# A change to a kernel

A Trainium2 kernel in raw Bass. Each change is traced through the code before it is run; then its result is given, and at the end why.

## The inputs

From the reference program:

~~~python
D_MODEL = 1024
BATCH = 1
SEQ = 256
DEPTH = 2
MIX = D_MODEL
A_WIDTH = MIX // 2
M_WIDTH = MIX - A_WIDTH
A_HEADS = 4
A_DH = A_WIDTH // (2 * A_HEADS)
A_DV = 2 * A_DH
M_HEADS = 4
M_DH = M_WIDTH // M_HEADS
CONV_K = 4
CHUNK = 64
Q_BLOCK = 128
N_BUCKETS = 32
MAX_DIST = 128
D_FF = (7 * D_MODEL) // 2
N_EXPERTS = 8
TOP_K = 2
EPS = 1e-6
IN_SIZES = (A_WIDTH, A_WIDTH, A_WIDTH, M_WIDTH, M_WIDTH, M_WIDTH, M_WIDTH, M_HEADS, M_HEADS)
IN_W = sum(IN_SIZES)
IN_SPLITS = tuple(int(s) for s in np.cumsum(IN_SIZES)[:-1])
kernel_name = "hymba_diffattn_mlstm_moe_trunk"
F32 = jnp.float32
_drawn_inputs = setup_inputs
def setup_inputs(seed: int = 0) -> dict:
    key = jax.random.key(seed)
    ks = jax.random.split(key, 24)
    n_dense = (DEPTH + 1) // 2
    n_moe = DEPTH // 2
    D = D_MODEL
    nrm = jax.random.normal
    gate_b = jnp.stack([
        0.1 * nrm(ks[8], (DEPTH, M_HEADS), F32),
        jnp.linspace(3.0, 6.0, M_HEADS, dtype=F32)[None, :] + 0.1 * nrm(ks[9], (DEPTH, M_HEADS), F32),
    ], axis=1)
    return {
        "x": nrm(ks[0], (BATCH, SEQ, D), F32),
        "c": nrm(ks[1], (BATCH, D), F32),
        "rel_bias": 0.5 * nrm(ks[2], (N_BUCKETS, A_HEADS), F32),
        "ada_w": 0.5 * D ** -0.5 * nrm(ks[3], (DEPTH, D, 6 * D), F32),
        "ada_b": 0.02 * nrm(ks[4], (DEPTH, 6 * D), F32),
        "norm_g": 1.0 + 0.05 * nrm(ks[5], (DEPTH, 4, D), F32),
        "w_in": D ** -0.5 * nrm(ks[6], (DEPTH, D, IN_W), F32),
        "gate_b": gate_b,
        "conv_w": CONV_K ** -0.5 * nrm(ks[10], (DEPTH, CONV_K, 2 * M_WIDTH), F32),
        "conv_b": 0.02 * nrm(ks[11], (DEPTH, 2 * M_WIDTH), F32),
        "lam_vec": 0.1 * nrm(ks[12], (DEPTH, 4, A_DH), F32),
        "attn_norm_g": 1.0 + 0.05 * nrm(ks[13], (DEPTH, A_DV), F32),
        "mlstm_norm_g": 1.0 + 0.05 * nrm(ks[14], (DEPTH, M_WIDTH), F32),
        "w_out": MIX ** -0.5 * nrm(ks[15], (DEPTH, MIX, D), F32),
        "ffn_w1": D ** -0.5 * nrm(ks[16], (n_dense, D, D_FF), F32),
        "ffn_w3": D ** -0.5 * nrm(ks[17], (n_dense, D, D_FF), F32),
        "ffn_w2": D_FF ** -0.5 * nrm(ks[18], (n_dense, D_FF, D), F32),
        "router_w": D ** -0.5 * nrm(ks[19], (n_moe, D, N_EXPERTS), F32),
        "moe_w1": D ** -0.5 * nrm(ks[20], (n_moe, N_EXPERTS, D, D_FF), F32),
        "moe_w3": D ** -0.5 * nrm(ks[21], (n_moe, N_EXPERTS, D, D_FF), F32),
        "moe_w2": D_FF ** -0.5 * nrm(ks[22], (n_moe, N_EXPERTS, D_FF, D), F32),
    }
def setup_inputs(seed=0):
    import zlib
    import numpy as np
    out = dict(_drawn_inputs(seed))
    spreads = {}
    factors = {'conv_b': 5.485}
    for name, (base, spread) in spreads.items():
        noise = np.random.default_rng([zlib.crc32(name.encode()), seed]).standard_normal(out[name].shape)
        drawn = base * np.exp(spread * noise) if base else spread * noise
        out[name] = jnp.asarray(drawn.astype(out[name].dtype))
    for name, factor in factors.items():
        out[name] = (out[name] * factor).astype(out[name].dtype)
    return out
~~~

## The kernel

This version passes the check below. Parts that the changes do not touch are left out, as marked.

~~~python
import math
from contextlib import ExitStack
import numpy as np
import concourse.bass as bass
from concourse import mybir
F32 = mybir.dt.float32
F32R = mybir.dt.float32r
I32 = mybir.dt.int32
U32 = mybir.dt.uint32
ACT = mybir.ActivationFunctionType
ALU = mybir.AluOpType
AX = mybir.AxisListType.X
P = 128
S = 256
NT = S // P
D = 1024
# ... lines 17 to 22 left out
NC = 512
# ... lines 24 to 31 left out
GROUPS = [("gate", 0), ("up", 0)]
for _c in range(1, NCH):
    GROUPS += [("gate", _c), ("up", _c), ("down", _c - 1)]
GROUPS += [("down", NCH - 1)]
PASS_Q = 4 * len(GROUPS)
LAST_Q = {g: 4 * i + 3 for i, g in enumerate(GROUPS)}
assert PASS_Q % MOE_RAW == 0 and PASS_Q % SPLIT == 0
def turn_after(c, blocks):
    if c == 0:
        return LAST_Q[("gate", 1)]
    return LAST_Q[("down", c - 1)] - (2 if blocks == 1 else 0)
W_IN = [("mq", 1536), ("mk", 2048), ("mv", 2560), ("mo", 3072), ("aq", 0), ("ak", 512), ("av", 1024)]
# ... lines 44 to 49 left out
ADA_ORDER = [0, 1, 2, 3, 4, 7, 8, 9, 6, 5]
ADA_EARLY = 5
LATE_ADA = [(0, 10), (0, 11)] + [(1, n) for n in range(12)]
# ... lines 53 to 58 stand in the diff
        for q in range(4):
            yield ("ada", 0, n), q
    for l in range(L):
# ... lines 62 to 69 left out
        if l == 0:
            for i in range(len(GROUPS)):
                p = ("ada", *next(late)) if i in LATE_BESIDE else None
                for q in range(4):
                    yield ("ffn", 0, i), q
                    if p is not None:
                        yield p, q
PLAN = list(plan())
RAW_AT, SPLIT_AT = {}, {}
for _p, _q in PLAN:
    RAW_AT[_p, _q] = len(RAW_AT)
    if _p[0] != "ada":
        SPLIT_AT[_p, _q] = len(SPLIT_AT)
# ... lines 83 to 106 left out
def trunk(nc, x, c, rel_bias, ada_w, ada_b, norm_g, w_in, gate_b, conv_w, conv_b, lam_vec, attn_norm_g,
          mlstm_norm_g, w_out, ffn_w1, ffn_w3, ffn_w2, router_w, moe_w1, moe_w3, moe_w2, tables, out):
    with ExitStack() as ctx:
# ... lines 110 to 112 left out
        def sem(name):
            if name not in sems:
                sems[name] = ctx.enter_context(nc.semaphore(name))
            return sems[name]
# ... lines 117 to 123 left out
        xs = sb("xs", [P, NT, D])
        xn = sb("xn", [P, NT, D])
        K = sb("K", [P, 1536])
        grow = sb("grow", [P, 3, D])
# ... lines 128 to 140 left out
        small = sb("small", [P, 64])
        att = sb("att", [P, H, 8])
        area = sb("area", [P, 13568])
        ident, negm, before, iota, ones = (K[:, i * P:(i + 1) * P] for i in range(5))
# ... lines 145 to 169 left out
        acc1 = part(0, len(LATE_ADA), NC)
        pool_w = part(11264, 2, NC)
        ytmp0 = part(6144, D)
        ytmp1 = part(8192, D)
# ... lines 174 to 179 left out
        y_sb = part(0, NT, D)
        ye_sb = part(2048, D)
# ... lines 182 to 200 left out
        PS = ctx.enter_context(nc.psum_tensor("PS", [P, 8, 512], F32))
        scratch = nc.dram_tensor("bias_rows_dram", [H, P, 384], F32)
        def source(p, q):
# ... lines 204 to 206 left out
            if kind == "in":
                at = W_IN[n][1]
# ... lines 209 to 212 left out
        def hidden_source(w1, w3, w2, n, q):
            what, ch = GROUPS[n]
# ... lines 215 to 227 left out
        class Pass:
            def __init__(self, blocks, chunks_before, e=None, round_=0):
                self.blocks, self.e, self.round = blocks, e, round_
                self.chunks_before = chunks_before
            def _v(self, base, per):
                base += per * NE * self.round
                return base if self.e is None else self.e * per + base
            def raw(self, q):
                if self.e is None:
                    return RAW_AT[("ffn", 0, q // 4), q % 4] + 1
                return self._v(RAW_MOE + q + 1, PASS_Q)
            def moe_loaded(self, q):
                return self._v(16 * (q // MOE_RAW + 1), 16 * PASS_Q // MOE_RAW)
            def split(self, q):
                if self.e is None:
                    return SPLIT_AT[("ffn", 0, q // 4), q % 4] + 1
                return self._v(SPLIT_MOE + q + 1, PASS_Q)
            def split_static(self, q):
                return (SPLIT_AT[("ffn", 0, 0), 0] if self.e is None else SPLIT_MOE) + q
            def chunk(self, ch):
# ... lines 248 to 253 stand in the diff
            def gate_bank(self, b):
                return b if self.blocks == 2 else 0
            def up_bank(self, b):
                return 2 + b if self.blocks == 2 else 1
            def turn_bank(self, b):
                return 2 + b if self.blocks == 2 else 7
        dense = Pass(NT, 0)
# ... lines 261 to 268 left out
        def _(sync):
            for r, (p, q) in enumerate(PLAN):
                if r >= RAW:
                    sync.wait_ge(sem("raw_used"), r - RAW + 1)
                wide = p[0] == "ffn" and GROUPS[p[2]][0] == "down"
                sync.dma_start(raw_slot(r, wide), source(p, q)).then_inc(sem(f"raw_loaded{r % RAW}"), 16)
            def expert_load(e, q, free):
                w1, w3, w2 = (w[0, bass.ds(e, 1)].rearrange("o a b -> (o a) b") for w in (moe_w1, moe_w3, moe_w2))
                what = GROUPS[q // 4][0]
                dst = moe_slot(q) if what == "down" else moe_slot(q).rearrange("p (k n) -> p k n", k=2)
                sync.wait_ge(sem("raw_used"), free)
                sync.dma_start(dst, hidden_source(w1, w3, w2, q // 4, q % 4)
                               ).then_inc(sem(f"moe_loaded{q % MOE_RAW}"), 16)
            def moe_round(r):
                base = RAW_MOE + r * NE * PASS_Q
                for q in range(MOE_RAW):
                    if r == 0 and q < RAW:
                        free = RAW_MOE - (RAW_MOE - 1 - q) % RAW
                    elif r == 0:
                        if q == RAW:
                            sync.wait_ge(sem("hT_lo_done"), TURNS)
# ... lines 290 to 305 left out
            for i in range(NT):
                sync.wait_ge(sem("x_final"), i + 1)
                sync.dma_start(out[0, i * P:(i + 1) * P, :], xs[:, i, :]).then_inc(sem("out_stored"), 16)
            sync.wait_ge(sem("out_stored"), 16 * NT)
        @block.gpsimd
        def _(pool):
# ... lines 312 to 317 left out
            def gate_row_loads(l, sub, g, n):
                at = (2 + 3 * sub) * D
                pool.dma_start(grow[:, g, :], ada_b[l, at:at + D].partition_broadcast(P)
                               ).then_inc(sem(f"grow_loaded{2 * l + sub}"), 16)
                pool.dma_start(ngb[:, n, :], norm_g[l, 1 + 2 * sub, :].partition_broadcast(P)
                               ).then_inc(sem(f"grow_loaded{2 * l + sub}"), 16)
# ... lines 324 to 329 left out
            def ada_sums(first, last):
                for i in range(first * KT, last * KT):
# ... lines 332 to 334 left out
                    if k == 0:
                        nc.gpsimd.tensor_scalar(acc, row, cact[:, k:k + 1], None, ALU.mult).then_inc(sem("pool_scaled"), 1)
                        pool.wait_ge(sem("pool_scaled"), i + 1)
                    else:
                        nc.gpsimd.tensor_scalar(row, row, cact[:, k:k + 1], None, ALU.mult).then_inc(sem("pool_scaled"), 1)
                        pool.wait_ge(sem("pool_scaled"), i + 1)
                        nc.gpsimd.tensor_tensor(acc, acc, row, ALU.add).then_inc(sem("pool_added"), 1)
# ... lines 342 to 357 left out
            pool.wait_ge(sem("x_added"), 2)
# ... lines 359 to 361 left out
            pool.wait_ge(sem("hT_lo_done"), 12)
# ... lines 363 to 366 left out
        def _(act):
# ... lines 368 to 377 left out
            ):
                n = src.shape[0]
                act.dma_start(tabs[at:at + n, t, :], src).then_inc(sem("rows_loaded"), 16)
            for i in range(NT):
                act.dma_start(xs[:, i, :], x[0, i * P:(i + 1) * P, :]).then_inc(sem(f"x_loaded{i}"), 16)
            done = [0]
            def after(ins):
                done[0] += 1
                ins.then_inc(sem("act_step"), 1)
                act.wait_ge(sem("act_step"), done[0])
            def hi_quarter(src, w, w_free):
                if w_free is not None:
                    act.wait_ge(sem("w_used"), w_free)
                nc.scalar.activation(w_hi[:, w % SPLIT, :], src, ACT.Copy).then_inc(sem("hi_ready"), 1)
            def plan_quarter(p, q):
                w = SPLIT_AT[p, q]
                r = RAW_AT[p, q]
                act.wait_ge(sem(f"raw_loaded{r % RAW}"), 16 * (r // RAW + 1))
                hi_quarter(raw[:, r % RAW, :], w, w - SPLIT + 1 if w >= SPLIT else None)
            def ahead(p):
                for q in range(AHEAD):
                    plan_quarter(p, q)
# ... lines 400 to 412 stand in the diff
                    act.wait_ge(sem(taken[0]), taken[1])
                for b in range(4):
                    turns[0] += 1
                    t = turns[0]
                    act.wait_ge(sem("turned"), t)
                    if t > 2:
                        act.wait_ge(sem("hT_lo_done"), t - 2)
# ... lines 420 to 425 left out
                                         ACT.Copy).then_inc(sem("hT_hi_done"), 1)
# ... lines 427 to 433 stand in the diff
            act.wait_ge(sem("bias_rows"), 1)
            nc.scalar.activation(brows, PS[:, 0:4, 0:384], ACT.Copy).then_inc(sem("bias_rows_copied"), 1)
            act.wait_ge(sem("lam_sums"), 1)
            nc.scalar.activation(lamc[:, 0:4], small[:, 8:12], ACT.Exp).then_inc(sem("lam_exp"), 1)
            def evacuate(l, n):
                name = W_IN[n][0]
                b = 2 * (n % 2)
                act.wait_ge(sem("w_used"), SPLIT_AT[("in", l, n), 3] + 1)
# ... lines 442 to 445 left out
                elif name == "ak":
# ... lines 447 to 470 left out
            def mixer(l):
# ... lines 472 to 487 left out
                for h in range(H + 2):
                    if h < H:
# ... lines 490 to 493 left out
                        for cc in range(2):
                            for i in range(NT):
                                o, w = (0, P) if i == 0 else (P, S)
                                at = 2 * cc + i
                                ins = nc.scalar.activation(
                                    pr[:, h % 2, cc, o:o + w], PS[:, score_bank(h) + cc, o:o + w], ACT.Exp,
                                    bias=att[:, h, at:at + 1], accum_out=att[:, h, 4 + at:5 + at])
# ... lines 501 to 507 left out
                    if h == H:
                        act.wait_ge(sem("head_squares"), l + 1)
                        roots[0] += 1
                        root(mroot, msq, roots[0], 1.0 / P)
                    if h >= 2:
                        g = h - 2
                        act.wait_ge(sem("head_mixed"), H * l + g + 1)
                        for i in range(NT):
                            after(nc.scalar.activation(sqh, xn[:, i, g * P:(g + 1) * P], ACT.Square,
                                                       accum_out=small[:, 16 + 4 * i + g:17 + 4 * i + g]))
                roots[0] += 1
                root(small[:, 24:32], small[:, 16:24], roots[0], 1.0 / P)
                split_turned(lambda k: mixA[:, k:k + 1], lambda k: 0.0)
# ... lines 521 to 532 stand in the diff
                for ch in range(NCH):
                    if q == LAST_Q[("gate", ch)] + SPLIT:
                        act.wait_ge(sem("w_used"), ps.split(LAST_Q[("gate", ch)]))
                        for b in range(ps.blocks):
                            ins = nc.scalar.activation(hidden[:, b, :], PS[:, ps.gate_bank(b), :], ACT.Silu)
                        ins.then_inc(sem("silu_done"), 1)
                    if q == turn_after(ch, ps.blocks) + SPLIT:
                        act.wait_ge(sem("hidden_turned"), ps.chunk(ch))
                        for b in range(ps.blocks):
# ... lines 542 to 544 left out
            ahead(("in", 0, 0))
            split_turned(lambda k: modA[:, 0, k:k + 1], lambda k: modcol[:, k:k + 1], ("ada_taken", 4))
            mixer(0)
            for q in range(PASS_Q):
# ... lines 549 to 559 stand in the diff
            nc.scalar.activation(tw[:, 2:4], tw[:, 0:2], ACT.Exp).then_inc(sem("top_exp"), 1)
            def modulate(k, n):
# ... lines 562 to 571 left out
            def moe_round(r):
# ... lines 573 to 576 left out
                with act.Fori(0, NE) as e:
                    ps = moe_pass(e, r)
                    for q in range(PASS_Q):
                        extras(ps, q)
                        if q == 4:
                            act.wait_ge(sem("w_used"), ps.split(0))
                            nc.scalar.activation(ye_sb.rearrange("p (a b) -> p a b", a=2), PS[:, 4:6, :], ACT.Copy
# ... lines 584 to 589 left out
                        if q == PASS_Q - 1:
                            act.wait_ge(sem("w_used"), ps.split(LAST_Q[("up", NCH - 1)]))
                            expert_hi(e + g0 + 2)
                        act.wait_ge(sem(f"moe_loaded{q % MOE_RAW}"), ps.moe_loaded(q))
                        hi_quarter(moe_slot(q), ps.split_static(q), ps.split(q) - SPLIT)
                act.wait_ge(sem("w_used"), SPLIT_MOE + (r + 1) * NE * PASS_Q)
                nc.scalar.activation(ye_sb.rearrange("p (a b) -> p a b", a=2), PS[:, 4:6, :], ACT.Copy
                                     ).then_inc(sem("ye_ready"), 1)
            moe_round(0)
            act.wait_ge(sem("flag_ready"), 1)
# ... lines 600 to 606 stand in the diff
            def after(ins):
                done[0] += 1
                ins.then_inc(sem("dve_step"), 1)
                dve.wait_ge(sem("dve_step"), done[0])
            def lo_quarter(src, w, hi):
                dve.wait_ge(sem("hi_ready"), hi)
                nc.vector.tensor_tensor(w_lo[:, w % SPLIT, :], src, w_hi[:, w % SPLIT, :],
                                        ALU.subtract).then_inc(sem("raw_used"), 1)
            def plan_quarter(p, q):
                lo_quarter(raw[:, RAW_AT[p, q] % RAW, :], SPLIT_AT[p, q], SPLIT_AT[p, q] + 1)
            roots = [0]
            def ahead(p):
                for q in range(AHEAD):
                    plan_quarter(p, q)
            def invert_root(dst, src):
# ... lines 622 to 632 stand in the diff
                    turns[0] += 1
                    dve.wait_ge(sem("hT_hi_done"), turns[0])
                    nc.vector.tensor_tensor(hT_lo[:, 2 * b:2 * b + 2, :], htmp[:, b % 2, :].rearrange("p (k n) -> p k n", k=2),
                                            hT_hi[:, 2 * b:2 * b + 2, :], ALU.subtract).then_inc(sem("hT_lo_done"), 1)
            def ada_acc(l, n):
                if (l, n) in LATE_ADA:
                    return acc1[:, LATE_ADA.index((l, n)), :]
                return acc0[:, n % 2, :] if n < 5 else acc56[:, n - 5, :]
            def ada_sum(l, n, q):
# ... lines 642 to 644 left out
                r = RAW_AT[("ada", l, n), q]
                dve.wait_ge(sem(f"raw_loaded{r % RAW}"), 16 * (r // RAW + 1))
                v = raw_slot(r, False)
                for j in range(2):
                    k = 2 * q + j
                    if k == 0:
                        ins = nc.vector.tensor_scalar(acc, v[:, j, :], cact[:, k:k + 1], None, ALU.mult)
                    else:
                        ins = nc.vector.scalar_tensor_tensor(acc, v[:, j, :], cact[:, k:k + 1], acc, ALU.mult, ALU.add)
                    if j == 0:
                        after(ins)
                ins.then_inc(sem("raw_used"), 1)
                dve.wait_ge(sem("raw_used"), r + 1)
            def gate_row(l, n, bank, g, gain):
                sub, half = (0 if n // 2 == 2 else 1), slice((n % 2) * NC, (n % 2 + 1) * NC)
                dve.wait_ge(sem(f"grow_loaded{2 * l + sub}"), 32)
                after(nc.vector.tensor_tensor(grow[:, g, half], PS[:, bank, :], grow[:, g, half], ALU.add))
                return nc.vector.tensor_tensor(grow[:, g, half], grow[:, g, half], ngb[:, gain, half], ALU.mult)
            def mod_columns(l, n, count, bank):
                c = slice(4 * n, 4 * (n + count))
                after(nc.vector.tensor_tensor(modcol[:, c], PS[:, bank, c],
                                              colT[:, 1, 48 * l + c.start:48 * l + c.stop], ALU.add))
            def mod_scale(l, sub):
                at, s = 8 * (4 * l + 2 * sub), 8 * (1 + 3 * sub)
                return nc.vector.scalar_tensor_tensor(modA[:, sub, :], modcol[:, s:s + 8], 1.0, colT[:, 0, at:at + 8],
                                                      ALU.add, ALU.mult)
            def ada_take(n):
                i = ADA_ORDER.index(n)
                dve.wait_ge(sem("ada_summed"), i + 1 if i < ADA_EARLY else len(ADA_ORDER))
# ... lines 674 to 682 left out
                ins.then_inc(sem("ada_taken"), 1)
            def late_row(m, l, n, bank, g, gain):
                dve.wait_ge(sem("late_rows_summed"), m)
                gate_row(l, n, bank, g, gain).then_inc(sem("late_rows_taken"), 1)
                dve.wait_ge(sem("late_rows_taken"), m)
            def conv(l, half, tap):
                if tap == 0:
                    dve.wait_ge(sem("w_used"), SPLIT_AT[("in", l, half), 3] + 1)
# ... lines 691 to 694 left out
                for j in range(4):
# ... lines 696 to 701 left out
                    else:
                        ins = nc.vector.scalar_tensor_tensor(qk[:, n, tap:S], psv[:, 0:S - tap], wt, qk[:, n, tap:S],
                                                             ALU.mult, ALU.add)
# ... lines 705 to 712 left out
            def gate_rows_in(l):
                dve.wait_ge(sem("gates_done"), l + 1)
                after(nc.vector.memset(grows[:, 7, :], 1.0))
                nc.vector.tensor_scalar(zi, PS[0:H, 7, 0:S], gbias[:, 2 * l:2 * l + 1], None, ALU.add)
                nc.vector.tensor_scalar(zf, PS[0:H, 7, S:2 * S], gbias[:, 2 * l + 1:2 * l + 2], None, ALU.add
                                        ).then_inc(sem("gate_pre"), 1)
            def gate_chain(l):
                dve.wait_ge(sem("log_done"), l + 1)
                after(nc.vector.scalar_tensor_tensor(lnf, zf, 0.0, lnf, ALU.min, ALU.subtract))
                after(nc.vector.tensor_tensor_scan(cum, grows[:, 7, :], lnf, 0.0, ALU.mult, ALU.add))
                after(nc.vector.tensor_tensor(a_row, zi, cum, ALU.subtract))
# ... lines 724 to 740 stand in the diff
                return v.unsqueeze(2).to_broadcast([P, H, P])
            def mlstm_weights(l, h):
# ... lines 743 to 745 left out
                nc.vector.scalar_tensor_tensor(Sw, PS[:, 5, 0:384], float(P) ** -0.5, E, ALU.mult, ALU.mult
                                               ).then_inc(sem("sw_done"), 1)
            def mlstm_out(l):
# ... lines 749 to 751 left out
                after(nc.vector.scalar_tensor_tensor(dn, dn, -1.0, dn, ALU.mult, ALU.max))
# ... lines 753 to 755 left out
                for i in range(NT):
                    nc.vector.tensor_tensor(heads(xn[:, i, NC:D]), heads(PS[:, 6 + i, :]), wide(dn[:, 4 * i:4 * i + 4]),
                                            ALU.mult).then_inc(sem("num_taken"), 1)
                    dve.wait_ge(sem("num_taken"), NT * l + i + 1)
            def mlstm_gate(l, i):
                v = xn[:, i, NC:D]
# ... lines 762 to 775 left out
            def combine(l, h):
# ... lines 777 to 786 left out
                for i in range(NT):
                    ins = nc.vector.scalar_tensor_tensor(xn[:, i, o], PS[:, 4 + h % 2, i * P:(i + 1) * P], r[:, i:i + 1], xn[:, i, o],
                                                         ALU.mult, ALU.subtract)
                ins.then_inc(sem("head_mixed"), 1)
            def mixer(l):
                split_gates(l, l)
                for n in range(len(W_IN)):
                    for q in range(4):
# ... lines 795 to 807 left out
                            nc.vector.tensor_copy(acol[:], PS[:, 7, 0:16].rearrange("p (a b) -> p a b", a=NT)
                                                  ).then_inc(sem("gate_cols_copied"), 1)
# ... lines 810 to 815 stand in the diff
                nc.vector.tensor_scalar(mixA[:, 0:H], colT[:, 2, l:l + 1].to_broadcast([P, H]),
                                        float(1.0 - (0.8 - 0.6 * math.exp(-0.3 * l))), None, ALU.mult)
                after(nc.vector.tensor_copy(mixA[:, H:2 * H], colT[:, 2, 2 + 4 * l:6 + 4 * l]))
                mlstm_out(l)
                for h in range(H + 2):
# ... lines 821 to 826 left out
                    if h == H:
                        invert_root(mroot, mroot)
                        for i in range(NT):
                            nc.vector.tensor_tensor(heads(xn[:, i, NC:D]), heads(xn[:, i, NC:D]),
                                                    wide(mroot[:, 4 * i:4 * i + 4]), ALU.mult)
                invert_root(small[:, 24:32], small[:, 24:32])
                for i in range(NT):
                    nc.vector.tensor_tensor(heads(xn[:, i, 0:NC]), heads(xn[:, i, 0:NC]),
                                            wide(small[:, 24 + 4 * i:28 + 4 * i]), ALU.mult).then_inc(sem("mixed_ready"), 1)
                split_turned()
                for n in range(2):
# ... lines 838 to 848 stand in the diff
                    if q == LAST_Q[("up", ch)] + SPLIT:
                        dve.wait_ge(sem("w_used"), ps.split(LAST_Q[("up", ch)]))
                        dve.wait_ge(sem("silu_done"), ps.chunk(ch))
                        for b in range(ps.blocks):
                            ins = nc.vector.tensor_tensor(hidden[:, b, :], PS[:, ps.up_bank(b), :], hidden[:, b, :], ALU.mult)
                        ins.then_inc(sem("hidden_ready"), 1)
                    if q == turn_after(ch, ps.blocks) + SPLIT:
                        dve.wait_ge(sem("sT_hi_done"), ps.chunk(ch))
                        for b in range(ps.blocks):
# ... lines 858 to 867 left out
            def lambda_sums():
                dve.wait_ge(sem("lam_loaded"), 16)
                lv = lamrow.rearrange("p (a b) d -> p a b d", b=2)
                after(nc.vector.tensor_tensor(lamp, lv[:, :, 0, :], lv[:, :, 1, :], ALU.mult))
                nc.vector.tensor_reduce(small[:, 8:12], lamp, AX, ALU.add).then_inc(sem("lam_sums"), 1)
            nc.vector.memset(eps[:], EPS).then_inc(sem("eps_ready"), 1)
            dve.wait_ge(sem("cact_ready"), 1)
            for n in range(4):
                for q in range(4):
                    ada_sum(0, n, q)
# ... lines 878 to 884 stand in the diff
            ada_take(3)
            ahead(("in", 0, 0))
            split_turned()
            dve.wait_ge(sem("lam_exp"), 1)
            for l in range(L):
                lam_init = 0.8 - 0.6 * math.exp(-0.3 * l)
                after(nc.vector.scalar_tensor_tensor(lamc[:, 4 + l:5 + l], lamc[:, 2 * l:2 * l + 1], float(lam_init),
                                                     lamc[:, 2 * l + 1:2 * l + 2], ALU.add, ALU.subtract))
# ... lines 893 to 895 left out
            for g in range(len(GROUPS)):
                for q in range(4):
                    extras(dense, 4 * g + q)
                    if g or q >= AHEAD:
# ... lines 900 to 920 stand in the diff
            nc.vector.tensor_copy(lgT, PS[0:NE, 6, 0:S]).then_inc(sem("logit_rows"), 1)
# ... lines 922 to 933 left out
            nc.vector.tensor_tensor(sel[:, :, 0:NE], pick[:, 0], pick[:, 1], ALU.add).then_inc(sem("sel_ready"), 1)
            dve.wait_ge(sem("ranks_done"), 1)
            after(nc.vector.tensor_copy(ranks[:, :, 0:NE], PS[:, 6, 16:32].rearrange("p (a b) -> p a b", a=NT)))
            def router_rest():
                dve.wait_ge(sem("top_exp"), 1)
                after(nc.vector.tensor_scalar(tw[:, 4:6], tw[:, 2:4], 1.0, None, ALU.add))
# ... lines 940 to 967 left out
            def moe_round(r):
                g0 = (NE + 1) * r
                if r:
                    nc.vector.tensor_scalar(ranks, ranks, -float(P), None, ALU.add).then_inc(sem("ranks_moved"), 1)
# ... lines 972 to 977 left out
                with dve.Fori(0, NE) as e:
                    ps = moe_pass(e, r)
                    for q in range(PASS_Q):
# ... lines 981 to 987 left out
                        if q == PASS_Q - 1:
                            expert_lo(e + g0 + 2)
                        lo_quarter(moe_slot(q), ps.split_static(q), ps.split(q))
# ... lines 991 to 993 left out
            over = dve.value_load(flag[0:1, 0:1], min_val=0, max_val=1)
# ... lines 995 to 1001 stand in the diff
                nc.tensor.matmul(dst, a_hi, b_hi, start=start, stop=False, skip_group_check=True)
# ... lines 1003 to 1009 left out
            turned = [0]
# ... lines 1011 to 1030 stand in the diff
                if n in POOL_ADA:
                    m = POOL_ADA.index(n)
                    pe.wait_ge(sem("pool_added"), (KT - 1) * (m + 1))
                    acc = accp[m]
                else:
                    pe.wait_ge(sem("raw_used"), RAW_AT[("ada", 0, n), 3] + 1)
                    acc = acc0[:, n % 2, :] if n < 5 else acc56[:, n - 5, :]
                if n:
                    pe.wait_ge(sem("ada_taken"), min(ADA_ORDER.index(n), ADA_EARLY))
                if n // 2 == 2:
                    mm(PS[:, 5 if n == 4 else 1, :], ones, acc).then_inc(sem("ada_summed"), 1)
                else:
                    columns(acc, n, 0 if n >= 6 else 4).then_inc(sem("ada_summed"), 1)
            def columns(acc, n, bank):
                for j in range(4):
                    ins = mm(PS[:, bank, 4 * n + j:4 * n + j + 1], acc[:, j * P:(j + 1) * P], ones[:, 0:1])
                return ins
            def late_rows(first, rows):
                for m, (l, n, bank) in enumerate(rows):
                    mm(PS[:, bank, :], ones, acc1[:, LATE_ADA.index((l, n)), :]).then_inc(sem("late_rows_summed"), 1)
            def small_rows(l, dsts):
                pe.wait_ge(sem("gw_split"), l + 1)
                n = 8 // len(dsts)
                for i, dst in enumerate(dsts):
                    c = slice(i * n, (i + 1) * n)
                    for k in range(KT):
# ... lines 1057 to 1065 stand in the diff
                                    hi[:, j, :], lo[:, j, :], k == 0, k == KT - 1)
                return ins
# ... lines 1068 to 1084 left out
            def mlstm_logits(l, h):
# ... lines 1086 to 1088 left out
                else:
                    pe.wait_ge(sem("qk_ready"), 2 * (l + 1))
                    if l == 0:
                        pe.wait_ge(sem("ada_taken"), ADA_EARLY)
                    else:
                        pe.wait_ge(sem("late_rows_taken"), 6)
# ... lines 1095 to 1149 left out
            def mixer(l):
                for n, (name, _) in enumerate(W_IN):
                    piece_free(l, n)
                    b = 2 * (n % 2)
                    for q in range(4):
# ... lines 1155 to 1159 left out
                        w = SPLIT_AT[("in", l, n), q]
                        pe.wait_ge(sem("raw_used"), RAW_AT[("in", l, n), q] + 1)
                        if n == 0:
                            split_ready(q)
                        if name in FEATURE_MAJOR:
                            ins = feature_quarter(w, q, b)
                        else:
                            ins = token_quarter(w, q, (b, b + 1))
                        ins.then_inc(sem("w_used"), 1)
                    if n == 0:
# ... lines 1170 to 1175 stand in the diff
                            mm(PS[:, 7, 8 * i:8 * i + 4], grows[:, 4, i * P:(i + 1) * P], ident[0:H, 0:H])
                            ins = mm(PS[:, 7, 8 * i + 4:8 * i + 8], grows[:, 6, i * P:(i + 1) * P], ident[0:H, 0:H])
# ... lines 1178 to 1181 left out
                for h in range(H):
                    turn_probs(l, h)
                    if h + 2 < H:
# ... lines 1185 to 1202 stand in the diff
                pe.wait_ge(sem("raw_used"), ps.raw(q))
                if ps.e is None and q < 4:
                    split_ready(q)
                if qq == 0 and what == "gate" and ch == 1:
# ... lines 1207 to 1216 stand in the diff
                                        w_hi[:, w % SPLIT, n * NC:(n + 1) * NC], w_lo[:, w % SPLIT, n * NC:(n + 1) * NC],
                                        ch == 0 and qq == 0, ch == NCH - 1 and qq == 3)
                else:
                    hi, lo = split_view(w)
                    for b in range(ps.blocks):
                        bank = ps.gate_bank(b) if what == "gate" else ps.up_bank(b)
                        for j in range(2):
# ... lines 1224 to 1230 stand in the diff
                        for b in range(ps.blocks):
                            for f in range(4):
                                ins = nc.tensor.transpose(PS[:, ps.turn_bank(b), f * P:(f + 1) * P],
                                                          hidden[:, b, f * P:(f + 1) * P], ident)
                        ins.then_inc(sem("hidden_turned"), 1)
# ... lines 1236 to 1245 left out
            turn("xn_ready", (1, 2))
            pe.wait_ge(sem("cols_ready"), 1)
# ... lines 1248 to 1266 stand in the diff
            for i in range(NT):
                ins = nc.tensor.transpose(PS[:, 7, 8 * i:8 * i + 8], lgT[:, i * P:(i + 1) * P], ident[0:NE, 0:NE])
# ... lines 1269 to 1275 left out
            def gather():
                for k in range(KT):
                    for i in range(NT):
                        ins = mm(PS[:, 2 + k // 4, (k % 4) * P:(k % 4 + 1) * P], xn[:, i, k * P:(k + 1) * P], disp[:, i, :],
                                 k % 4 == 0 and i == 0, i == NT - 1)
                ins.then_inc(sem("gathered"), 1)
            def scatter():
                for i in range(NT):
                    for n in range(2):
                        ins = mm(PS[:, (6 if i == 0 else 2) + n, :], combT[:, i * P:(i + 1) * P], ye_sb[:, n * NC:(n + 1) * NC])
# ... lines 1286 to 1320 left out
            pe.wait_ge(sem("y_complete"), 1)
# ... lines 1322 to 1336 left out
~~~

## The check

Each version is built for the chip and then run in the instruction-level simulator with its race detector on. The run must end, and the outputs must be finite and agree with the reference within bounds. A version can fail by a data race, a semaphore race, a deadlock, NaN or inf, wrong values, a read of memory that it has not written, or a refusal by the build. The simulator fills memory that was never written with NaN and refuses most reads of bytes that still belong to an earlier tile. The race detector takes semaphore waits and drains, with what follows from them, as order. Queue order serves between TensorE's matmuls and transposes, except in the row-tile case below; on another engine it does not order a compute instruction's write after an earlier compute instruction's read, whatever the distance. It also counts as data races, when nothing orders them, two engines on one PSUM bank and 32-partition quadrant, reads included; two matmuls from different row tiles of one tiling mode into one bank and quadrant; and two Pool instructions in which different Q7 cores both read or both write the same 16 partitions, the cores being counted from each operand's start partition. A wait on an engine's compute instruction covers its earlier compute instructions. Most reads of SBUF or PSUM bytes last written under another tensor's name are refused, padding included.

## Change 1, to the kernel above

~~~diff
--- before.py
+++ after.py
@@ -53,6 +53,7 @@
 LATE_POOL = LATE_ADA[8:]
 LATE_BESIDE = (1, 3, 6, 8, 11, 13, 15, 17)
 TURNS = 4 * 6
+LATE_ROWS_1 = [(4, 4, 0, 1, 3), (5, 5, 0, 1, 4), (10, 6, 2, 3, 5), (11, 6, 2, 3, 16)]
 def plan():
     late = iter(LATE_ADA)
     for n in range(4):
@@ -248,6 +249,8 @@
                 return self._v(self.chunks_before + ch + 1, NCH)
             def expert(self, n=1):
                 return self._v(n, 1)
+            def blocks_of(self, tile):
+                return range(self.blocks) if tile is None else [tile]
             def turned_cols(self, ch, b):
                 at = (b if self.blocks == 2 else ch % 2) * P
                 return slice(at, at + P)
@@ -400,13 +403,24 @@
             def root(dst, src, n, scale):
                 nc.scalar.activation(dst, src, ACT.Sqrt, bias=eps[:, 0:1], scale=scale).then_inc(sem("root_done"), 1)
             roots = [0]
-            def norm_tokens(src, junk, what, n):
+            def norm_token(src, junk, i):
+                after(nc.scalar.activation(junk, src, ACT.Square, accum_out=small[:, i:i + 1]))
+                roots[0] += 1
+                root(small[:, 2 + i:3 + i], small[:, i:i + 1], roots[0], 1.0 / D)
+            def between_layers(k, last, following):
                 for i in range(NT):
-                    if what is not None:
-                        act.wait_ge(sem(what[i]), n[i])
-                    after(nc.scalar.activation(junk(i), src(i), ACT.Square, accum_out=small[:, i:i + 1]))
-                    roots[0] += 1
-                    root(small[:, 2 + i:3 + i], small[:, i:i + 1], roots[0], 1.0 / D)
+                    if i == 0:
+                        act.wait_ge(sem("y_first"), k + 1)
+                    else:
+                        act.wait_ge(sem("w_used"), last)
+                    junk = xn[:, i, :]
+                    norm_token(PS[:, 4 + 2 * i:6 + 2 * i, :], junk.rearrange("p (a b) -> p a b", a=2), i)
+                    if following is not None:
+                        plan_quarter(following, 2 * i)
+                    act.wait_ge(sem("x_added"), NT * k + i + 1)
+                    norm_token(xs[:, i, :], junk, i)
+                    if following is not None and i == 0:
+                        plan_quarter(following, 1)
             turns = [0]
             def split_turned(scale, bias, taken=None):
                 if taken is not None:
@@ -427,7 +441,9 @@
             act.wait_ge(sem("c_loaded"), 16)
             nc.scalar.activation(cact[:], cT[:], ACT.Silu).then_inc(sem("cact_ready"), 1)
             act.wait_ge(sem("eps_ready"), 1)
-            norm_tokens(lambda i: xs[:, i, :], lambda i: xn[:, i, :], ("x_loaded0", "x_loaded1"), (16, 16))
+            for i in range(NT):
+                act.wait_ge(sem(f"x_loaded{i}"), 16)
+                norm_token(xs[:, i, :], xn[:, i, :], i)
             act.wait_ge(sem("cols_turned"), 1)
             after(nc.scalar.activation(colT[:].rearrange("p a b -> p (a b)")[:, 0:240], PS[:, 4, 0:240], ACT.Copy))
             nc.scalar.activation(colT[:, 2, 0:10], PS[:, 4, 2 * P:2 * P + 10], ACT.Copy).then_inc(sem("cols_ready"), 1)
@@ -521,12 +537,7 @@
                 for n in range(2):
                     for q in range(0 if n else AHEAD, 4):
                         plan_quarter(("out", l, n), q)
-                if l == 0:
-                    ahead(("ffn", 0, 0))
-                act.wait_ge(sem("w_used"), SPLIT_AT[("out", l, 1), 3] + 1)
-                norm_tokens(lambda i: PS[:, 4 + 2 * i:6 + 2 * i, :], lambda i: xn[:, i, :].rearrange("p (a b) -> p a b", a=2),
-                            None, None)
-                norm_tokens(lambda i: xs[:, i, :], lambda i: xn[:, i, :], ("x_added",) * 2, (4 * l + 1, 4 * l + 2))
+                between_layers(2 * l, SPLIT_AT[("out", l, 1), 3] + 1, ("ffn", 0, 0) if l == 0 else None)
                 split_turned(lambda k: modA[:, 1, k:k + 1], lambda k: modcol[:, 24 + k:25 + k],
                              ("late_cols_taken", 1) if l else ("ada_taken", 10))
             def extras(ps, q):
@@ -549,11 +560,7 @@
                 extras(dense, q)
                 if q >= AHEAD:
                     plan_quarter(("ffn", 0, q // 4), q % 4)
-            ahead(("in", 1, 0))
-            act.wait_ge(sem("w_used"), dense.split(PASS_Q - 1))
-            norm_tokens(lambda i: PS[:, 4 + 2 * i:6 + 2 * i, :], lambda i: xn[:, i, :].rearrange("p (a b) -> p a b", a=2),
-                        None, None)
-            norm_tokens(lambda i: xs[:, i, :], lambda i: xn[:, i, :], ("x_added",) * 2, (3, 4))
+            between_layers(1, dense.split(PASS_Q - 1), ("in", 1, 0))
             split_turned(lambda k: modA[:, 0, k:k + 1], lambda k: modcol[:, k:k + 1], ("late_cols_taken", 1))
             mixer(1)
             act.wait_ge(sem("top_gap"), 1)
@@ -600,7 +607,9 @@
             over = act.value_load(flag[0:1, 0:1], min_val=0, max_val=1)
             with act.If(over > 0):
                 moe_round(1)
-            norm_tokens(lambda i: y_sb[:, i, :], lambda i: ye_sb, ("y_complete",) * 2, (1, 1))
+            for i in range(NT):
+                act.wait_ge(sem("y_complete"), i + 1)
+                norm_token(y_sb[:, i, :], ye_sb, i)
         @block.vector
         def _(dve):
             done = [0]
@@ -622,11 +631,10 @@
                 roots[0] += 1
                 dve.wait_ge(sem("root_done"), roots[0])
                 after(nc.vector.reciprocal(dst, src))
-            def normalise():
-                for i in range(NT):
-                    invert_root(small[:, 4 + i:5 + i], small[:, 2 + i:3 + i])
-                    nc.vector.tensor_scalar(xn[:, i, :], xs[:, i, :], small[:, 4 + i:5 + i], None,
-                                            ALU.mult).then_inc(sem("xn_ready"), 1)
+            def normalise(i):
+                invert_root(small[:, 4 + i:5 + i], small[:, 2 + i:3 + i])
+                nc.vector.tensor_scalar(xn[:, i, :], xs[:, i, :], small[:, 4 + i:5 + i], None,
+                                        ALU.mult).then_inc(sem("xn_ready"), 1)
             turns = [0]
             def split_turned():
                 for b in range(4):
@@ -724,17 +732,24 @@
                 after(nc.vector.tensor_tensor_scan(run_max, a_row, a_row, 0.0, ALU.max, ALU.max))
                 after(nc.vector.tensor_scalar(zi, run_max, -1.0, None, ALU.mult))
                 nc.vector.tensor_tensor(stab, cum, run_max, ALU.add).then_inc(sem("gate_ready"), 1)
-            def post(l, sub, y, n):
-                ytmp = ytmp0 if n == 0 else ytmp1
+            def post(l, sub, y, k, i):
+                ytmp = ytmp0 if k == 0 else ytmp1
+                invert_root(small[:, 4 + i:5 + i], small[:, 2 + i:3 + i])
+                after(nc.vector.scalar_tensor_tensor(ytmp.rearrange("p (a b) -> p a b", a=2), y, small[:, 4 + i:5 + i],
+                                                     grow[:, (sub, 2 * sub)[l], :].rearrange("p (a b) -> p a b", a=2),
+                                                     ALU.mult, ALU.mult))
+                nc.vector.tensor_tensor(xs[:, i, :], xs[:, i, :], ytmp, ALU.add).then_inc(
+                    sem("x_final" if k == 3 else "x_added"), 1)
+                if k < 3:
+                    dve.wait_ge(sem("x_added"), NT * k + i + 1)
+            def between_layers(l, sub, k, following):
                 for i in range(NT):
-                    invert_root(small[:, 4 + i:5 + i], small[:, 2 + i:3 + i])
-                    after(nc.vector.scalar_tensor_tensor(ytmp.rearrange("p (a b) -> p a b", a=2), y(i), small[:, 4 + i:5 + i],
-                                                         grow[:, (sub, 2 * sub)[l], :].rearrange("p (a b) -> p a b", a=2),
-                                                         ALU.mult, ALU.mult))
-                    nc.vector.tensor_tensor(xs[:, i, :], xs[:, i, :], ytmp, ALU.add).then_inc(
-                        sem("x_final" if n == 3 else "x_added"), 1)
-                    if n < 3:
-                        dve.wait_ge(sem("x_added"), NT * n + i + 1)
+                    post(l, sub, PS[:, 4 + 2 * i:6 + 2 * i, :], k, i)
+                    if following is not None:
+                        plan_quarter(following, 2 * i)
+                    normalise(i)
+                    if following is not None and i == 0:
+                        plan_quarter(following, 1)
             def heads(v):
                 return v.rearrange("p (h d) -> p h d", h=H)
             def wide(v):
@@ -810,6 +825,10 @@
                         for h in range(H):
                             if 4 * (n - 4) + q == DECAY_AT[h] + 3:
                                 mlstm_weights(l, h)
+                        if l == 1:
+                            for m, (piece, bank, g, gain, at) in enumerate(LATE_ROWS_1):
+                                if 4 * n + q == at:
+                                    late_row(3 + m, 1, piece, bank, g, gain)
                         if n or q >= AHEAD:
                             plan_quarter(("in", l, n), q)
                 ahead(("out", l, 0))
@@ -838,11 +857,9 @@
                     for q in range(0 if n else AHEAD, 4):
                         plan_quarter(("out", l, n), q)
                 if l == 0:
-                    ahead(("ffn", 0, 0))
                     for m in ADA_ORDER[ADA_EARLY:]:
                         ada_take(m)
-                post(l, 0, lambda i: PS[:, 4 + 2 * i:6 + 2 * i, :], 2 * l)
-                normalise()
+                between_layers(l, 0, 2 * l, ("ffn", 0, 0) if l == 0 else None)
                 split_turned()
             def extras(ps, q):
                 for ch in range(NCH):
@@ -878,7 +895,8 @@
                 if n == 0:
                     relative_bias()
                     lambda_sums()
-                    normalise()
+                    for i in range(NT):
+                        normalise(i)
                     dve.wait_ge(sem("cols_ready"), 1)
                 else:
                     ada_take(n - 1)
@@ -900,21 +918,15 @@
                         plan_quarter(("ffn", 0, g), q)
                     if g in LATE_BESIDE:
                         ada_sum(*LATE_ADA[LATE_BESIDE.index(g)], q)
-            ahead(("in", 1, 0))
-            late_row(1, 0, 10, 1, 1, 0)
-            late_row(2, 0, 11, 2, 1, 0)
+            late_row(1, 0, 10, 0, 1, 0)
+            late_row(2, 0, 11, 1, 1, 0)
             dve.wait_ge(sem("late_cols_summed"), 1)
-            mod_columns(1, 0, 4, 0)
-            mod_columns(1, 6, 4, 0)
+            mod_columns(1, 0, 4, 2)
+            mod_columns(1, 6, 4, 2)
             mod_scale(1, 0)
             mod_scale(1, 1).then_inc(sem("late_cols_taken"), 1)
-            late_row(3, 1, 4, 3, 0, 1)
-            post(0, 1, lambda i: PS[:, 4 + 2 * i:6 + 2 * i, :], 1)
-            normalise()
+            between_layers(0, 1, 1, ("in", 1, 0))
             split_turned()
-            late_row(4, 1, 5, 4, 0, 1)
-            late_row(5, 1, 10, 5, 2, 3)
-            late_row(6, 1, 11, 7, 2, 3)
             mixer(1)
             split_gates(2, None)
             dve.wait_ge(sem("gates_done"), 3)
@@ -995,7 +1007,8 @@
             with dve.If(over > 0):
                 moe_round(1)
             nc.vector.memset(small[:, 58:59], 0.0).then_inc(sem("y_complete"), 1)
-            post(1, 1, lambda i: y_sb[:, i, :].rearrange("p (a b) -> p a b", a=2), 3)
+            for i in range(NT):
+                post(1, 1, y_sb[:, i, :].rearrange("p (a b) -> p a b", a=2), 3, i)
         @block.tensor
         def _(pe):
             def three(dst, a_hi, a_lo, b_hi, b_lo, start, stop):
@@ -1011,20 +1024,20 @@
             def turn(src_sem, counts):
                 for i in range(NT):
                     pe.wait_ge(sem(src_sem), counts[i])
-                if turned[0]:
-                    pe.wait_ge(sem("hT_lo_done"), turned[0])
-                if turned[0] == 8:
-                    pe.wait_ge(sem("ada_taken"), 10)
-                if turned[0] == 12:
-                    pe.wait_ge(sem("late_rows_taken"), 3)
-                for b in range(4):
-                    for j in range(2):
-                        for i in range(NT):
+                    if i == 0 and turned[0]:
+                        pe.wait_ge(sem("hT_lo_done"), turned[0])
+                    if i == 0 and turned[0] == 8:
+                        pe.wait_ge(sem("ada_taken"), len(ADA_ORDER))
+                    if i == 0 and turned[0] == 12:
+                        pe.wait_ge(sem("late_cols_taken"), 1)
+                    for b in range(4):
+                        for j in range(2):
                             k = 2 * b + j
                             ins = nc.tensor.transpose(PS[:, b, j * S + i * P:j * S + (i + 1) * P],
                                                       xn[:, i, k * P:(k + 1) * P], ident)
-                    ins.then_inc(sem("turned"), 1)
-                    turned[0] += 1
+                        if i == NT - 1:
+                            ins.then_inc(sem("turned"), 1)
+                turned[0] += 4
             def split_ready(q=3):
                 pe.wait_ge(sem("hT_lo_done"), turned[0] - 3 + max(q, 1))
             def ada_reduce(n):
@@ -1057,9 +1070,9 @@
                         split_ready(k // 2)
                         ins = three(dst, gw_hi[:, k, c], gw_lo[:, k, c], hT_hi[:, k, :], hT_lo[:, k, :], k == 0, k == KT - 1)
                 ins.then_inc(sem("gates_done"), 1)
-            def token_quarter(w, q, banks):
+            def token_quarter(w, q, banks, tiles=range(NT)):
                 hi, lo = split_view(w)
-                for i in range(NT):
+                for i in tiles:
                     for j in range(2):
                         k = 2 * q + j
                         ins = three(PS[:, banks[i], :], hT_hi[:, k, i * P:(i + 1) * P], hT_lo[:, k, i * P:(i + 1) * P],
@@ -1170,6 +1183,9 @@
                         small_rows(l, [PS[0:H, 7, 0:S], PS[0:H, 7, S:2 * S]])
                     if l == 0 and n == 2:
                         ada_reduce(4)
+                    if l == 1 and n == 2:
+                        pe.wait_ge(sem("late_rows_taken"), 5)
+                        late_rows(5, [(1, LATE_ROWS_1[3][0], LATE_ROWS_1[3][1])])
                     if n == 3:
                         pe.wait_ge(sem("gate_ready"), l + 1)
                         for i in range(NT):
@@ -1185,18 +1201,24 @@
                         scores(l, h + 2)
                     attn_sums(l, h)
                 turn("mixed_ready", (NT * l + 1, NT * l + 2))
-                for n in range(2):
+                for q in range(4):
+                    w = SPLIT_AT[("out", l, 0), q]
+                    pe.wait_ge(sem("raw_used"), RAW_AT[("out", l, 0), q] + 1)
+                    split_ready(q)
+                    token_quarter(w, q, (4, 6)).then_inc(sem("w_used"), 1)
+                if l == 0:
+                    for m in ADA_ORDER[ADA_EARLY:]:
+                        ada_reduce(m)
+                for i in range(NT):
                     for q in range(4):
-                        w = SPLIT_AT[("out", l, n), q]
-                        pe.wait_ge(sem("raw_used"), RAW_AT[("out", l, n), q] + 1)
-                        if n == 0:
-                            split_ready(q)
-                        token_quarter(w, q, (4 + n, 6 + n)).then_inc(sem("w_used"), 1)
-                    if l == 0 and n == 0:
-                        for m in ADA_ORDER[ADA_EARLY:]:
-                            ada_reduce(m)
+                        pe.wait_ge(sem("raw_used"), RAW_AT[("out", l, 1), q] + 1)
+                        ins = token_quarter(SPLIT_AT[("out", l, 1), q], q, (5, 7), [i])
+                        if i == NT - 1:
+                            ins.then_inc(sem("w_used"), 1)
+                        elif q == 3:
+                            ins.then_inc(sem("y_first"), 1)
                 turn("xn_ready", (4 * l + 3, 4 * l + 4))
-            def hidden_quarter(ps, q):
+            def hidden_quarter(ps, q, tile=None):
                 what, ch = GROUPS[q // 4]
                 qq = q % 4
                 w = ps.split_static(q)
@@ -1207,10 +1229,10 @@
                     pe.wait_ge(sem("silu_done"), ps.chunk(0))
                 if qq == 0 and what == "up" and ch > 0 and ps.blocks == 2:
                     pe.wait_ge(sem("sT_lo_done"), ps.chunk(ch - 1))
-                if qq == 0 and what == "down":
+                if qq == 0 and what == "down" and tile != 1:
                     pe.wait_ge(sem("sT_lo_done"), ps.chunk(ch))
                 if what == "down":
-                    for b in range(ps.blocks):
+                    for b in ps.blocks_of(tile):
                         c = ps.turned_cols(ch, b)
                         for n in range(2):
                             ins = three(PS[:, 4 + 2 * b + n, :], sT_hi[:, qq, c], sT_lo[:, qq, c],
@@ -1224,7 +1246,10 @@
                             k = 2 * qq + j
                             ins = three(PS[:, bank, :], hT_hi[:, k, b * P:(b + 1) * P], hT_lo[:, k, b * P:(b + 1) * P],
                                         hi[:, j, :], lo[:, j, :], k == 0, k == KT - 1)
-                ins.then_inc(sem("w_used"), 1)
+                if tile != 0:
+                    ins.then_inc(sem("w_used"), 1)
+                elif qq == 3:
+                    ins.then_inc(sem("y_first"), 1)
                 for c2 in range(NCH):
                     if q == turn_after(c2, ps.blocks):
                         pe.wait_ge(sem("hidden_ready"), ps.chunk(c2))
@@ -1248,19 +1273,19 @@
             for n in range(4):
                 ada_reduce(n)
             mixer(0)
-            for q in range(PASS_Q):
+            for q in range(PASS_Q - 4):
                 hidden_quarter(dense, q)
-            pe.wait_ge(sem("raw_used"), RAW_AT[("in", 1, 0), 0])
+            late_rows(0, ((0, 10, 0), (0, 11, 1)))
             pe.wait_ge(sem("sT_lo_done"), NCH)
-            late_rows(0, ((0, 10, 1), (0, 11, 2)))
             pe.wait_ge(sem("pool_added"), (KT - 1) * (len(POOL_ADA) + len(LATE_POOL)))
             for n in (0, 1, 2, 3, 6, 7, 8, 9):
-                ins = columns(acc1[:, LATE_ADA.index((1, n)), :], n, 0)
+                ins = columns(acc1[:, LATE_ADA.index((1, n)), :], n, 2)
             ins.then_inc(sem("late_cols_summed"), 1)
-            late_rows(2, ((1, 4, 3),))
-            pe.wait_ge(sem("x_added"), 4)
-            late_rows(3, ((1, 5, 4), (1, 10, 5), (1, 11, 7)))
+            for i in range(NT):
+                for q in range(PASS_Q - 4, PASS_Q):
+                    hidden_quarter(dense, q, i)
             turn("xn_ready", (5, 6))
+            late_rows(2, [(1, piece, bank) for piece, bank, *_ in LATE_ROWS_1[:3]])
             mixer(1)
             small_rows(2, [PS[0:NE, 6, 0:S]])
             pe.wait_ge(sem("logit_rows"), 1)
~~~

### Trace

**Step 1. Hunks in order.**
- `LATE_ROWS_1`: four tuples (piece, bank, g, gain, at), banks 4, 5, 6, 6.
- `blocks_of(tile)`: block range for `hidden_quarter`.
- ACT: `norm_tokens` becomes `norm_token(src, junk, i)` and `between_layers`; new semaphore `y_first`; touches `small`, `xn`, PS banks 4-7.
- ACT start, sub-layers and end: callers rewritten; the last one waits `y_complete` at `i + 1`.
- DVE: `normalise(i)`, `post(l, sub, y, k, i)`, `between_layers`; late rows 3-6 move into `mixer(1)`; late rows 1-2 now use banks 0, 1, and the columns bank 2.
- PE: `turn` goes tile by tile; `token_quarter` takes `tiles`; the out projection's second half and the last dense down group go tile by tile; a `late_rows(5, ...)` in the mixer; the sums of late rows 1-2 and of the late columns move ahead of the last down group.

**Step 2. Do the root counts pair?**
ACT in `between_layers` issues roots y0, x0, y1, x1. DVE inverts post(0), normalise(0), post(1), normalise(1): the same order. Before x0, ACT waits `x_added` NT*k+1, which DVE posts after reading `small[:, 2]`, so the rewrite of `small[:, 0]` and `small[:, 2]` is ordered. The junk `xn[:, i, :]` was last read by PE's transposes, which precede the PE instruction behind `y_first` or `w_used`. `normalise` waits the second root before overwriting the junk. This closes.

**Step 3. `y_first` values.**
Out layer 0 gives 1, the dense tile 0 at qq 3 gives 2, out layer 1 gives 3. ACT waits k+1 with k = 0, 1, 2. They match.

**Step 4. Does tile 0 collide with PE's work on tile 1?**
The out first half uses banks (4, 6), the second (5, 7). Tile 0 is therefore banks 4-5 and tile 1 banks 6-7. While ACT and DVE read 4-5, PE writes bank 7, or 6 and 7 in the dense group. The Trainium skill's PSUM page makes the conflict unit bank × quadrant, and these banks are disjoint. ACT and DVE do not meet on 4-5, since DVE waits for ACT's root.

**Step 5. Can PE hold four weight quarters?**
Tile 0 passes over four quarters with no `w_used`, so all four must be resident. The value of SPLIT is left out. PASS_Q = 84 (21 groups) must be divisible by it, and three quarters are planned ahead (0, 1, 2), which fits AHEAD = 3 and SPLIT = 4; those values are not printed. With 4, quarter 83 needs quarter 79 released, and it was. ACT's plan of the following quarter 0 needs the first tile-1 quarter, and PE reaches that without ACT. No cycle appears.

**Step 6. The last dense group.**
`range(PASS_Q - 4)` ends at q = 79, which is `turn_after(6, 2)`: PE waits `hidden_ready` for chunk 6, so SiLU has read banks 0-1, and it transposes into banks 2-3. `late_rows(0, ...)` then writes banks 0 and 1. Is the removed `raw_used` wait missed? Groups 0-19 include the last late group, 17, and `hidden_quarter(79)` waited on a later `raw_used`, so DVE's `acc1` sums are covered. Bank 2 columns follow `sT_lo_done` NCH, the value quarter 80 formerly awaited at the same place. The repeated calls with q = 80..83 trigger no second transpose, since the largest `turn_after` is 79.

**Step 7. `turn`.**
At turned 12 it waits `late_cols_taken` 1, which DVE posts after reading banks 0, 1 and 2. At 8 it waits `ada_taken` 10. The `turned` increment sits on tile 1's last transpose of each b, four per call, and `turned[0] += 4` agrees with that.

**Step 8. Late rows in the mixer.**
`late_rows(2, ...)` writes banks 4, 5, 6 after `xn_ready` 6, which follows both posts. Sums reach 5; DVE takes rows 3, 4, 5 at indices 3, 4, 5. PE after piece 2 waits `late_rows_taken` 5 and writes bank 6 again, giving sum 6, taken at index 16. `mlstm_logits` for layer 1 waits 6 taken, which protects bank 5. DVE takes row 6 before planning quarter 16, so no cycle shows in the printed lines.
The source of row 6 is `acc1` slot 13, area columns 6656-7167, now read while the mixer already runs. The mixer's buffers in `area` are left out, so whether one overlaps cannot be settled here.

**Step 9. The final norm.**
Old call: `norm_tokens(..., ("y_complete",) * 2, (1, 1))`, so both tiles wait for 1. New call:
`for i in range(NT): act.wait_ge(sem("y_complete"), i + 1)`.
Trip i = 0 waits for 1, trip i = 1 for 2. Who increments? The printed line is
`nc.vector.memset(small[:, 58:59], 0.0).then_inc(sem("y_complete"), 1)`, once, outside any loop, and the diff leaves it alone. PE's own wait is `sem("y_complete"), 1`. Might `y_complete` rise elsewhere? Left-out lines could hold an increment. But a separate memset whose only visible purpose is to carry this increment after `moe_round(1)`, with every old waiter asking for 1, says that 1 is the total; an earlier increment would have let the old waits pass too soon.

**Step 10. Following it.**
ACT passes i = 0 and issues the Square and the root for tile 0. DVE runs `post(..., 3, 0)`, so `x_final` becomes 1 and Sync stores tile 0. At i = 1 ACT stands at `y_complete >= 2`. DVE's `post(..., 3, 1)` calls `invert_root`, which waits for the next `root_done`, an instruction behind ACT's wait. DVE has no printed `y_complete` increment after the memset. Sync waits for `x_final` 2, then `out_stored` 32. Nobody can move, on every schedule.

**Step 11. Other places.**
`post` with k = 3 reuses `ytmp1` for tile 1; the `after` on the reciprocal covers the earlier add. `gate_row` for pieces 4, 5 picks `grow_loaded2` and for 10, 11 `grow_loaded3`, consistent with g = 0 and g = 2. Operands keep their dtypes on ACT, DVE and PE, and Pool touches no PSUM.

**Step 12. Weighing.**
One certain fault: the second trip's wait for `y_complete` 2 against a single increment. The unseen overlap of `acc1` slot 13 would be met earlier but is only possible. The forecast is a hang at the end of the run.

Verdict before the run: it deadlocks (chance of passing: 4 in 100).

### Result

The version deadlocked.

~~~text
DeadlockException: Deadlock detected!
simulate(): machine quiescent with 11 timeline(s) still parked — deadlock:
  The program has branches, so an instruction said to be still to come may never run.
  Core 0: ACT is stuck at I-4381 (Activation, kernel.py:407): y_complete (Sem204) is 1 and must be >= 2. Everything found on this core that adds to it has run; DVE I-6613 (Memset, kernel.py:1009) is the last in program order.
  Core 0: DVE is stuck at I-6622 (Reciprocal, kernel.py:633): root_done (Sem165) is 19 and must be >= 20. ACT I-4383 (Activation, kernel.py:404) would add 1, but comes 1 instruction after I-4381, where ACT is stuck.
  Core 0: SP is stuck at I-1970 (DMACopy, kernel.py:311): x_final (Sem138) is 1 and must be >= 2. DVE I-6626 (TensorTensor, kernel.py:741) would add 1, but comes 2 instructions after I-6622, where DVE is stuck.
  Core 0: PL is stuck at I-11666 (EventSemaphore, just after kernel.py:269): barrier_Pool_Activation_PE_DVE_SP_gat
~~~

## Trying a fix

Steps 9 and 10 found this fault: ACT I-4381 needs `y_complete` 2, yet memset I-6613 leaves 1, holding DVE at `root_done` 19 and SP at `x_final` 1. The repair is to ask for 1 on both trips. The message is cut at PL.

~~~diff
--- before.py
+++ after.py
@@ -609,5 +609,5 @@
                 moe_round(1)
             for i in range(NT):
-                act.wait_ge(sem("y_complete"), i + 1)
+                act.wait_ge(sem("y_complete"), 1)
                 norm_token(y_sb[:, i, :], ye_sb, i)
         @block.vector
~~~

With both trips asking for 1, ACT issues the second root, `root_done` reaches 20, DVE finishes the second `post`, and `x_final` reaches 2. The memset still follows all expert work, so the order of reads of `y_sb` is as before the change. The remaining risk is a race behind the stuck waits, or wrong values that the deadlock hid, the latter chiefly from the late read of `acc1` slot 13 in the mixer, whose neighbours in `area` are left out. A pass is likely. Chance of passing: 86 in 100.

The patched version passed the check.

The run confirms that one `y_complete` increment serves both tiles and that no race or wrong value was hidden behind the deadlock; the patched version was not run on a chip. The patch cures the fault and adds no order that the kernel before the change lacked. It gives up no overlap and no other part of the change. PE's printed wait for `y_complete` already asks for 1, so it needs no mending.

## Why change 1 failed

The deciding rule comes from the code: a wait above the total of all increments is never met. Before the change the tuple `(1, 1)` kept both thresholds at that total, and the memset's place after DVE's `moe_round` code let one increment announce both tiles of `y_sb`. A chip would hang too; the Trainium skill's page "Debugging Trainium Hangs" lists unsatisfiable semaphore waits as a cause.

The trace in hindsight. Steps 9 and 10 decided it, and both hold. Step 9 inferred, from the old waits of 1, that no left-out line adds to `y_complete` a second time; the message bears that out: the semaphore is 1 after everything found that adds to it has run. Step 5 assumed "AHEAD = 3 and SPLIT = 4", values not printed, and step 8 left open whether a mixer buffer overlaps `acc1` slot 13. The patched version keeps both the tile-by-tile passes and the late sixth row, so neither fails in the simulator.

To carry over. When a per-tile helper replaces a call with explicit wait counts, compare each new threshold with the old tuple and with the total of the increments: `i + 1` suits a semaphore raised once per tile, not one raised once for all tiles.
